# A change to a kernel

A Trainium2 kernel in Tile. Each change is traced through the code before it is run; then its result is given, and at the end why.

## The inputs

From the reference program:

~~~python
D_MODEL = 1024
BATCH = 1
SEQ = 256
DEPTH = 4
CHUNK = 64
QBLOCK = 128
ROPE_THETA = 10000.0
EPS = 1e-6
N_MIXERS = 3
N_A = (DEPTH + 2) // 3
N_B = (DEPTH + 1) // 3
N_C = DEPTH // 3
A_WIDTH = D_MODEL
CONV_WIDTH = 3
B_HEADS = 16
B_HEAD_DIM = 64
B_WIDTH = B_HEADS * B_HEAD_DIM
IDX_HEADS = 8
IDX_DIM = 64
IDX_ROPE_DIM = 32
TOPK_MAX = 256
B_IN_COLS = 4 * B_WIDTH + IDX_HEADS * IDX_DIM + IDX_DIM + IDX_HEADS
C_HEADS = 16
C_Q_LORA = 384
C_KV_LORA = 256
C_NOPE = 64
C_ROPE = 32
C_V = 64
C_QK = C_NOPE + C_ROPE
C_WIDTH = C_HEADS * C_V
C_IN_COLS = C_Q_LORA + C_KV_LORA + C_ROPE + C_WIDTH
DEPTH_2 = 2
N_MIXERS_2 = 2
EXPAND = 2
D_INNER = EXPAND * D_MODEL
POOL_WINDOWS = (2, 4, 8, 16)
N_POOL_GROUPS = len(POOL_WINDOWS)
POOL_GROUP_DIM = D_INNER // N_POOL_GROUPS
SB_HEADS = 16
SB_QK_DIM = 64
SB_V_DIM = D_INNER // SB_HEADS
SB_QK_WIDTH = SB_HEADS * SB_QK_DIM
Q_BLOCK = 128
RMS_EPS = 1e-6
N_POOL_LAYERS = (DEPTH_2 + 1) // 2
N_SB_LAYERS = DEPTH_2 // 2
def setup_inputs(seed=0):
    out = dict(first_inputs(seed))
    for name, value in second_inputs(seed + 1).items():
        if name != "x":
            out[name + "_2"] = value
    return out
def setup_inputs(seed=0):
    import zlib
    import numpy as np
    out = dict(_drawn_inputs(seed))
    spreads = {}
    factors = {'b_norm': 2.781,
     'b_q_norm': 8.0,
     'b_k_norm': 8.0,
     'c_norm': 8.0,
     'c_q_lat_norm': 8.0,
     'c_kv_lat_norm': 8.0,
     'c_q_norm': 8.0,
     'c_k_norm': 8.0,
     'norm_g_2': 4.042,
     'pool_scale_2': 7.192,
     'norm_f_2': 2.712}
    for name, (base, spread) in spreads.items():
        noise = np.random.default_rng([zlib.crc32(name.encode()), seed]).standard_normal(out[name].shape)
        drawn = base * np.exp(spread * noise) if base else spread * noise
        out[name] = __import__('jax').numpy.asarray(drawn.astype(out[name].dtype))
    for name, factor in factors.items():
        out[name] = (out[name] * factor).astype(out[name].dtype)
    return out
~~~

## The kernel

This version passes the check below. Parts that the changes do not touch are left out, as marked.

~~~python
import math
from contextlib import ExitStack
import numpy as np
import concourse.bass as bass
import concourse.tile as tile
from concourse import mybir
from concourse._compat import with_exitstack
F32 = mybir.dt.float32
F32R = mybir.dt.float32r
I32 = mybir.dt.int32
AF = mybir.ActivationFunctionType
OP = mybir.AluOpType
AX = mybir.AxisListType
P = 128
T = 256
D = 1024
EPS = 1e-6
NEG = -1.0e30
# ... lines 19 to 21 left out
def plan():
    units = []
    def full(label, name, idx, cols, k0=0, nk=8):
        units.append((label, [(name, idx, k0 + k, cols) for k in range(nk)]))
    def layer_a(j):
        for i in range(8):
            full(("ap", j, i), "a_w_in", (j,), ((1024 + 128 * i, 128), (2048 + 128 * i, 128)))
            full(("aq", j, i), "a_w_in", (j,), ((128 * i, 128), (3072 + 128 * i, 128)))
        for o in range(4):
            full(("ao", j, o), "a_w_out", (j,), ((256 * o, 256),))
    def split(label, pieces, sizes):
        at = 0
# ... lines 34 to 39 stand in the diff
        for i in range(4):
            full(("bqk"[0] + "qk"[part], i), "b_w_in", (0,), ((1024 * part + 256 * i, 256),))
    for i in range(4):
# ... lines 43 to 60 stand in the diff
    for i in range(8):
        full(("px", i), "pool_w_in_2", (0,), ((256 * i, 256),))
        full(("pz", i), "pool_w_in_2", (0,), ((2048 + 256 * i, 256),))
        if i >= 2 and i % 2 == 0:
            pgroup(i // 2 - 1)
    for h in range(2):
        for o in range(4):
            full(("po", h, o), "pool_w_out_2", (0,), ((256 * o, 256),), 8 * h)
            if h == 0 and o == 1:
                pgroup(3)
    for i in range(8):
        full(("sqk", i), "sb_w_in_2", (0,), ((128 * i, 128), (1024 + 128 * i, 128)))
    for i in range(8):
        full(("sz", i), "sb_w_in_2", (0,), ((4096 + 256 * i, 256),))
    for i in range(8):
        full(("sv", i), "sb_w_in_2", (0,), ((2048 + 256 * i, 256),))
    for h in range(2):
        for o in range(4):
            full(("so", h, o), "sb_w_out_2", (0,), ((256 * o, 256),), 8 * h)
    return units
# ... lines 81 to 94 left out
C_ID, C_VIS, C_STRICT, C_INV, C_CNT = 0, 128, 512, 896, 944
NCST = 1008
def constants():
# ... lines 98 to 100 left out
    vis = np.where(q[None, :] // 64 <= q[:, None] // 64, 0.0, NEG)
    strict = np.where(q[None, :] < q[:, None], 0.0, NEG)
    for off, m in ((C_VIS, vis), (C_STRICT, strict)):
# ... lines 104 to 111 left out
def net(ctx: ExitStack, tc: tile.TileContext, x: bass.AP, pos: bass.AP, w: bass.AP, vecs: bass.AP,
        rows: bass.AP, nfr: bass.AP, cst: bass.AP, out: bass.AP, dbg=None):
    nc = tc.nc
    V, S, G, PE = nc.vector, nc.scalar, nc.gpsimd, nc.tensor
    cp = ctx.enter_context(tc.tile_pool(name="cp", bufs=1))
    wp = ctx.enter_context(tc.tile_pool(name="wp", bufs=1))
    psp = ctx.enter_context(tc.tile_pool(name="psp", bufs=1, space=bass.MemoryType.PSUM))
    ctx.enter_context(tc.manual_schedule(engines={nc.tensor.engine, nc.sync.engine}))
    st = {"bank": 0, "lim": 8, "dma": 0, "conv": 0, "use": 0}
    def bank(name="b"):
        i = st["bank"] % st["lim"]
        st["bank"] += 1
        return psp.tile([P, 512], F32, tag=f"bank{i}", name=f"{name}_{st['bank']}")
    raws, his, los, done = {}, {}, {}, set()
    NU = len(PLAN)
    widths = [[sum(n for _, n in pc[3]) for pc in pieces] for _, pieces in PLAN]
    def load(upto):
        while st["dma"] <= min(upto, NU - 1):
            u = st["dma"]
            n = sum(widths[u])
            r = wp.tile([P, 2048], F32, tag="raw", bufs=NRAW, name=f"raw{u}")
            cuts = 4 if u < 1 else (2 if u < 2 else 1)
            for c in range(cuts):
                sl = slice(n * c // cuts, n * (c + 1) // cuts)
                nc.sync.dma_start(r[:, sl], w[u][:, sl])
            raws[u] = r
            st["dma"] += 1
    def convert_one():
        for _ in convert_steps():
            pass
    def convert_steps():
        u = st["conv"]
# ... lines 144 to 146 left out
        hi = wp.tile([P, 2048], F32R, tag="whi", bufs=NBUF, name=f"whi{u}")
# ... lines 148 to 150 left out
        st["conv"] += 1
        cuts = 4 if u < 1 else 2
        for c in range(cuts):
            sl = slice(n * c // cuts, n * (c + 1) // cuts)
            S.activation(hi[:, sl], r[:, sl], AF.Copy)
            V.tensor_tensor(lo[:, sl], r[:, sl], hi[:, sl].bitcast(F32), op=OP.subtract)
            yield
    def finish(u):
        done.add(u)
        low = st.get("low", 0)
        while low in done:
            low += 1
        st["low"] = low
        while st["conv"] < min(NU, low + NBUF):
            convert_one()
    def use(label):
        u = st["use"]
        assert PLAN[u][0] == label, (PLAN[u][0], label)
        st["use"] += 1
        offs = np.cumsum([0] + widths[u]).tolist()
        def pc(i):
            sl = slice(offs[i], offs[i + 1])
            return his[u][:, sl], los[u][:, sl]
        return u, pc
    first_in_bank = {}
    def mm3(bk, o, a, b, stop=False):
        for x_, y_ in ((a[0], b[0]), (a[0], b[1]), (a[1], b[0])):
            key = id(bk)
            new = key not in first_in_bank
            first_in_bank[key] = bk
            PE.matmul(o, x_, y_, start=new, stop=stop, skip_group_check=True)
    def mm_fm(bk, pc, rhs, ks, koff=0):
        for f in range(2):
            for k in ks:
# ... lines 185 to 192 stand in the diff
                mm3(bk, bk[:, 256 * tb:256 * tb + 256], (h[:, ts_], l[:, ts_]), pc(k - koff))
    xT = cp.tile([P, 8, T], F32, name="xT")
    vec = cp.tile([P, NVEC], F32, name="vec")
    nc.scalar.dma_start(vec, vecs)
    for c in range(4):
        nc.scalar.dma_start(xT[:, 2 * c:2 * c + 2], x[:, 2 * c:2 * c + 2])
    load(1)
    con = cp.tile([P, NCST], F32, name="con")
# ... lines 201 to 206 left out
    vis = con[:, C_VIS:C_VIS + 384]
# ... lines 208 to 215 left out
    def xtile(i, dt, name):
        return cp.tile([P, T], dt, tag=f"xhl{i}", name=f"{name}_{i}")
# ... lines 218 to 221 left out
    rinv = cp.tile([P, 2], F32, name="rinv")
    msum = cp.tile([P, 2], F32, name="msum")
    diag = cp.tile([P, 2, P], F32, name="diag")
    def xs(k):
# ... lines 226 to 228 left out
    def prep(o, gname, gi):
        for k in (2 * o, 2 * o + 1):
            g = vcol(gname, gi + k)
            xh[k] = xtile(k, F32R, f"xh{gname}{gi}")
            xl[k] = xtile(8 + k, F32R, f"xl{gname}{gi}")
            S.activation(xh[k], xT[:, k], AF.Identity, scale=g)
# ... lines 235 to 238 left out
        else:
            S.activation(sq, src, AF.Square)
            V.tensor_tensor(acc, acc, sq, op=OP.add)
    def resid(o, bk, gname, gi):
        dst = xT[:, 2 * o:2 * o + 2].rearrange("p a b -> p (a b)")
        V.tensor_tensor(dst, dst, bk, op=OP.add)
        if gname:
            prep(o, gname, gi)
    def rsqrt(dst, src, n, scale):
        V.tensor_scalar(src, src, scale, EPS, op0=OP.mult, op1=OP.add)
        G.tensor_tensor(dst, src, mhalf[:, :n], op=OP.pow)
    def norm1():
        bk = bank("ms")
        for tb in range(2):
# ... lines 253 to 255 left out
        V.tensor_scalar(msum, bk[:, 0:2], 1.0 / D, EPS, op0=OP.mult, op1=OP.add)
        G.tensor_tensor(rinv, msum, mhalf[:, 0:2], op=OP.pow)
    def norm2(square=False):
        for tb in range(2):
            V.tensor_scalar(diag[:, tb], ident, rinv[:, tb:tb + 1], None, op0=OP.mult)
        bk = bank("R")
# ... lines 262 to 270 left out
        if dbg is not None and name in dbg:
# ... lines 272 to 282 left out
    def rope_tables():
        with tc.tile_pool(name="rt", bufs=1) as rp:
# ... lines 285 to 291 left out
            V.tensor_scalar(nn, ang, 1.0 / (2.0 * math.pi), magic, op0=OP.mult, op1=OP.add)
# ... lines 293 to 296 left out
            for c in (c1, c2, c3):
                V.scalar_tensor_tensor(ang, nn, -c, ang, op0=OP.mult, op1=OP.add)
            lim = 3.1415925
            V.tensor_scalar(ang, ang, lim, -lim, op0=OP.min, op1=OP.max)
            mag = rp.tile([P, 2, 48], F32, name="mag")
            S.activation(mag, ang, AF.Abs)
            V.tensor_scalar(mag, mag, -1.0, 0.5 * math.pi, op0=OP.mult, op1=OP.add)
# ... lines 304 to 323 left out
    def rope_rot(x_, t1, t2, ct, st_, nh, half):
        V.tensor_tensor(t1, x_, ct[:, None, :].to_broadcast([P, nh, 2 * half]), op=OP.mult)
        V.tensor_tensor(t2[:, :, 0:half], x_[:, :, half:2 * half],
                        st_[:, None, 0:half].to_broadcast([P, nh, half]), op=OP.mult)
        V.tensor_tensor(t2[:, :, half:2 * half], x_[:, :, 0:half],
# ... lines 329 to 334 left out
    for _ in first:
        pass
    while st["conv"] < NBUF:
        convert_one()
    def layer_a(j, nxt, mid=None):
        with tc.tile_pool(name=f"a{j}", bufs=2) as ap:
# ... lines 341 to 343 left out
            us = [ap.tile([P, 2 + T], F32, name=f"u{i}", bufs=1) for i in range(2)]
            for u in us:
                V.memset(u[:, 0:2], 0.0)
            def post_p(i, bk):
                t1 = ap.tile([P, T], F32, name="t1")
                u = us[i % 2]
                V.tensor_tensor(t1, bk[:, 0:T], R2, op=OP.mult)
                V.tensor_tensor(u[:, 2:], bk[:, T:], t1, op=OP.mult)
                c0 = ap.tile([P, T], F32, name="c0")
                S.activation(c0, u[:, 2:], AF.Identity, scale=vcol("a_conv_w", 24 * j + 16 + i),
                             bias=vcol("a_conv_b", 8 * j + i))
                c1 = ap.tile([P, T], F32, name="c1")
                V.scalar_tensor_tensor(c1, u[:, 1:1 + T], vcol("a_conv_w", 24 * j + 8 + i), c0,
                                       op0=OP.mult, op1=OP.add)
                c2 = ap.tile([P, T], F32, name="c2")
                V.scalar_tensor_tensor(c2, u[:, 0:T], vcol("a_conv_w", 24 * j + i), c1,
                                       op0=OP.mult, op1=OP.add)
                cv[i] = c2
            def post_q(i, bk):
                bz = ap.tile([P, 512], F32, name="bz")
                V.tensor_tensor(v2(bz), v2(bk), bc2(R), op=OP.mult)
                sz = ap.tile([P, T], F32, name="sz")
                S.activation(sz, bz[:, T:], AF.Silu)
# ... lines 367 to 369 left out
                V.tensor_tensor(y2, y1, sz, op=OP.mult)
# ... lines 371 to 375 left out
            def ys(k):
                return yh[:, k], yl[:, k]
            out_fm([("ao", j, o) for o in range(4)], ys, nxt)
    def run_fm(items, post, square=False, mid=None):
        b0, b1 = bank(), bank()
        u0, p0 = use(items[0])
        mm_fm(b0, p0, xs, range(0, 6))
        u1, p1 = use(items[1])
        mm_fm(b1, p1, xs, range(0, 6))
        mm_fm(b0, p0, xs, (6, 7))
        finish(u0)
        mm_fm(b1, p1, xs, (6, 7))
        finish(u1)
        norm1()
        b2 = bank()
        u2, p2 = use(items[2])
        mm_fm(b2, p2, xs, range(8))
        norm2(square)
        for lab, bk in zip(items[:3], (b0, b1, b2)):
            post(lab, bk)
        finish(u2)
        for n, lab in enumerate(items[3:]):
# ... lines 398 to 400 left out
            u, p = use(lab)
            mm_fm(bk, p, xs, range(8))
            post(lab, bk)
            finish(u)
    def out_fm(labels, ys, nxt):
        b0, b1 = bank(), bank()
        u0, p0 = use(labels[0])
        mm_fm(b0, p0, ys, range(7))
        u1, p1 = use(labels[1])
        mm_fm(b1, p1, ys, range(7))
        mm_fm(b0, p0, ys, (7,))
        resid(0, b0, *nxt)
        finish(u0)
        mm_fm(b1, p1, ys, (7,))
        resid(1, b1, *nxt)
        finish(u1)
        for o in (2, 3):
            bk = bank()
            u, p = use(labels[o])
# ... lines 420 to 426 stand in the diff
            sm[p] = []
            for h in range(2):
                hd = 2 * p + h
                bk = bank("S")
                PE.matmul(bk[:, 0:128], qT(hd, slice(0, 128)), kT(hd, slice(0, 128)), start=True, stop=True)
                PE.matmul(bk[:, 128:384], qT(hd, slice(128, 256)), kT(hd, slice(0, 256)), start=True, stop=True)
                t = ap.tile([P, 384], F32, name="sm", bufs=3)
                for b, sl in enumerate((slice(0, 128), slice(128, 384))):
                    V.tensor_tensor_reduce(t[:, sl], bk[:, sl], bias[:, sl], 1.0, LOW, OP.add, OP.max,
                                           mx[:, 2 * b + h:2 * b + h + 1])
                sm[p].append(t)
            nb = ap.tile([P, 4], F32, name="nb")
            V.tensor_tensor(nb.rearrange("p (a b) -> p a b", a=2), mx.rearrange("p (a b) -> p a b", a=2),
                            nsc[:, :, 2 * p:2 * p + 2], op=OP.mult)
            su = ap.tile([P, 4], F32, name="su", bufs=4)
            ex[p] = []
            for h in range(2):
                hd = 2 * p + h
                e = ap.tile([P, 384], F32, name="ex", bufs=4)
                for b, sl in enumerate((slice(0, 128), slice(128, 384))):
                    c = 2 * b + h
                    S.activation(e[:, sl], sm[p][h][:, sl], AF.Exp, scale=sc[:, b, hd:hd + 1],
                                 bias=nb[:, c:c + 1], accum_out=su[:, c:c + 1])
                ex[p].append(e)
            rc[p] = su
        def t_stage(p):
            pt[p] = []
            for h in range(2):
# ... lines 455 to 463 left out
                pt[p].append(t)
        def o_stage(p):
            bk = bank("O")
            for h in range(2):
                v_ = slice(128 * p + 64 * h, 128 * p + 64 * h + 64)
                t = pt[p][h]
                PE.matmul(bk[:, 64 * h:64 * h + 64], t[:, 0:128], vt[:, 0, v_], start=True, stop=True)
                o1 = bk[:, 128 + 64 * h:128 + 64 * h + 64]
                PE.matmul(o1, t[:, 128:256], vt[:, 0, v_], start=True, stop=False)
                PE.matmul(o1, t[:, 256:384], vt[:, 1, v_], start=False, stop=True)
# ... lines 474 to 476 left out
            zs = sz[:, :, 128 * p:128 * p + 128].rearrange("p b (h d) -> p b h d", h=2)
# ... lines 478 to 480 left out
            yt[p] = ap.tile([P, 256], F32, name="yt")
            V.tensor_tensor(yt[p], bk[:, :256], zr.rearrange("p a b c -> p (a b c)"), op=OP.mult)
        def y_stage(p):
            bk = bank("Y")
            for b in range(2):
                PE.transpose(bk[:, 128 * b:128 * b + 128], yt[p][:, 128 * b:128 * b + 128], ident)
            yh = ap.tile([P, T], F32R, name="yh", bufs=8)
            yl = ap.tile([P, T], F32R, name="yl", bufs=8)
# ... lines 489 to 530 stand in the diff
            ap = pre.enter_context(tc.tile_pool(name="b1", bufs=2))
            ib = [bank("idx") for _ in range(4)]
            for i in range(3):
                u, pc = use(("bi", i))
                n0 = (0, 6, 11)[i]
                for q in range(n0, (6, 11, 16)[i]):
                    k, h = divmod(q, 2)
                    xk = xs(k)
                    for tb in range(2):
                        ts_ = slice(128 * tb, 128 * tb + 128)
                        mm3(ib[2 * tb + h], ib[2 * tb + h][:, :292], (xk[0][:, ts_], xk[1][:, ts_]), pc(q - n0))
                finish(u)
            norm1()
            idx = ap.tile([P, 2, 584], F32, name="idx", bufs=1)
            def post_idx():
                for tb in range(2):
                    for h in range(2):
                        S.activation(idx[:, tb, 292 * h:292 * h + 292], ib[2 * tb + h][:, :292], AF.Identity,
                                     scale=rinv[:, tb:tb + 1])
                wi = ap.tile([P, 2, 8], F32, name="wi", bufs=1)
                V.tensor_scalar(wi, idx[:, :, 576:584], 8.0 ** -0.5 * 64.0 ** -0.5, None, op0=OP.mult)
                for tb in range(2):
                    v = idx[:, tb, 0:576].rearrange("p (h d) -> p h d", h=9)[:, :, 0:32]
                    t1 = ap.tile([P, 9, 32], F32, name="it1", bufs=1)
                    t2 = ap.tile([P, 9, 32], F32, name="it2", bufs=1)
                    rope_rot(v, t1, t2, ci_t[:, tb], si_t[:, tb], 9, 16)
                    V.tensor_tensor(v, t1, t2, op=OP.add)
# ... lines 558 to 577 left out
            def idx_scores(heads, wi):
                for h in heads:
                    bk = bank("idx_s")
                    r = slice(64 * (h % 2), 64 * (h % 2) + 64)
# ... lines 582 to 585 left out
                    src = vis if h == 0 else score[(h + 1) % 2]
                    for b, sl in enumerate((slice(0, 128), slice(128, 384))):
                        V.scalar_tensor_tensor(score[h % 2][:, sl], rel[:, sl], wi[:, b, h:h + 1], src[:, sl],
                                               op0=OP.mult, op1=OP.add)
            bias = bp.tile([P, 384], F32, name="bias", bufs=1)
            wk = ap.tile([P, 384], F32, name="wk", bufs=1)
            m8 = [ap.tile([P, 8], F32, name=f"m8{b}", bufs=2) for b in range(2)]
            def topk(r):
                for b, sl in enumerate((slice(0, 128), slice(128, 384))):
                    m = ap.tile([P, 8], F32, name=f"mx8{b}")
                    src = score[1] if r == 0 else wk
                    V.max(m, src[:, sl])
                    V.match_replace(wk[:, sl], m, src[:, sl], LOW)
            def topk_bias():
                V.tensor_tensor(bias, wk, score[1], op=OP.is_equal)
                V.tensor_scalar(bias, bias, NEG, None, op0=OP.mult)
            qT = bp.tile([P, 8, T], F32, name="qT", bufs=1)
            kT = bp.tile([P, 8, T], F32, name="kT", bufs=1)
            sz = bp.tile([P, 2, D], F32, name="szb", bufs=1)
            scq = bp.tile([P, 2, 16], F32, name="scq", bufs=1)
            nscq = bp.tile([P, 2, 16], F32, name="nscq", bufs=1)
            qr = {}
            def post_qk(part, i, bk):
                t = ap.tile([P, 2, 4, 64], F32, name="qs", bufs=2)
                for tb in range(2):
                    S.activation(t[:, tb].rearrange("p h d -> p (h d)"), bk[:, 256 * tb:256 * tb + 256],
                                 AF.Identity, scale=rinv[:, tb:tb + 1])
# ... lines 613 to 615 left out
                V.tensor_reduce(ms, s_.rearrange("p (h d) -> p h d", d=64), axis=AX.X, op=OP.add)
                rk = ap.tile([P, 8], F32, name="rk")
                rsqrt(rk, ms, 8, 1.0 / 64)
                if part == 0:
                    for t_, f in ((scq, 0.125), (nscq, -0.125)):
# ... lines 621 to 623 left out
                c_t, s_t = (cq_t, sq_t) if part == 0 else (ck_t, sk_t)
                for tb in range(2):
                    t1 = ap.tile([P, 4, 64], F32, name="r1")
                    t2 = ap.tile([P, 4, 64], F32, name="r2")
                    rope_rot(t[:, tb], t1, t2, c_t[:, tb], s_t[:, tb], 4, 32)
                    V.tensor_tensor(o[:, tb], t1, t2, op=OP.add)
                if part == 1:
                    V.tensor_tensor(o.rearrange("p a h d -> p (a h) d"), o.rearrange("p a h d -> p (a h) d"),
                                    rk[:, :, None].to_broadcast([P, 8, 64]), op=OP.mult)
                qr[part, i] = o
            def qk_transpose(part, i):
                bk = bank("qkT")
                o = qr.pop((part, i))
                for c in range(2):
                    for tb in range(2):
                        PE.transpose(bk[:, 256 * c + 128 * tb:256 * c + 128 * tb + 128],
                                     o[:, tb, 2 * c:2 * c + 2].rearrange("p h d -> p (h d)"), ident)
                dst = (qT if part == 0 else kT)[:, 2 * i:2 * i + 2].rearrange("p a b -> p (a b)")
                S.activation(dst, bk, AF.Copy)
            def post_z(i, bk):
                for tb in range(2):
                    S.activation(sz[:, tb, 256 * i:256 * i + 256], bk[:, 256 * tb:256 * tb + 256], AF.Silu,
                                 scale=rinv[:, tb:tb + 1])
            def post_v(i, bk):
                for tb in range(2):
                    S.activation(vt[:, tb, 256 * i:256 * i + 256], bk[:, 256 * tb:256 * tb + 256], AF.Identity,
                                 scale=rinv[:, tb:tb + 1])
            def proj(lab, post, *a):
                bk = bank(lab[0])
                u, pc = use(lab)
                mm_tm(bk, pc, xs, range(8))
                post(*a, bk)
                finish(u)
            u, pc = use(("bq", 0))
            bq0 = bank("bq")
            mm_tm(bq0, pc, xs, range(8))
            wi = post_idx()
            post_qk(0, 0, bq0)
            finish(u)
            proj(("bq", 1), post_qk, 0, 1)
            idx_transpose()
            proj(("bq", 2), post_qk, 0, 2)
            qk_transpose(0, 0)
            idx_scores(range(0, 4), wi)
            proj(("bq", 3), post_qk, 0, 3)
            qk_transpose(0, 1)
            idx_scores(range(4, 8), wi)
            proj(("bk", 0), post_qk, 1, 0)
            qk_transpose(0, 2)
            topk(0)
            proj(("bk", 1), post_qk, 1, 1)
            qk_transpose(0, 3)
            topk(1)
            proj(("bk", 2), post_qk, 1, 2)
            qk_transpose(1, 0)
            topk(2)
            proj(("bk", 3), post_qk, 1, 3)
            qk_transpose(1, 1)
            topk(3)
            proj(("bz", 0), post_z, 0)
            qk_transpose(1, 2)
            topk(4)
            proj(("bz", 1), post_z, 1)
            qk_transpose(1, 3)
            topk(5)
            proj(("bz", 2), post_z, 2)
            topk(6)
            topk(7)
            topk_bias()
            proj(("bz", 3), post_z, 3)
# ... lines 694 to 714 stand in the diff
    def layer_c(nxt):
        with tc.tile_pool(name="c", bufs=1) as bp:
            pre = ExitStack()
            ap = pre.enter_context(tc.tile_pool(name="c1", bufs=2))
            qT = bp.tile([P, 16, T], F32, name="qTc")
            kT = []
            sz = bp.tile([P, 2, D], F32, name="szc")
            scq = bp.tile([P, 2, 16], F32, name="scqc")
            nscq = bp.tile([P, 2, 16], F32, name="nscqc")
            lms = bp.tile([P, 3, 2], F32, name="lms")
            lrs = bp.tile([P, 2, 2], F32, name="lrs")
            ib = [bank("lat") for _ in range(4)]
            for i in range(3):
                u, pc = use(("ci", i))
                n0 = (0, 6, 11)[i]
                for q in range(n0, (6, 11, 16)[i]):
                    k, h = divmod(q, 2)
                    xk = xs(k)
                    for tb in range(2):
                        ts_ = slice(128 * tb, 128 * tb + 128)
                        mm3(ib[2 * tb + h], ib[2 * tb + h][:, :336], (xk[0][:, ts_], xk[1][:, ts_]), pc(q - n0))
                finish(u)
# ... lines 737 to 739 left out
            def post_lat():
                for tb in range(2):
                    for h in range(2):
                        S.activation(lat[:, tb, 336 * h:336 * h + 336], ib[2 * tb + h][:, :336], AF.Identity,
                                     scale=rinv[:, tb:tb + 1])
                for tb in range(2):
                    for i, (a, b) in enumerate(((0, 384), (384, 640), (640, 672))):
                        S.activation(scr[:, :b - a], lat[:, tb, a:b], AF.Square, accum_out=lms[:, i, tb:tb + 1])
                for i, n in ((0, 384), (1, 256)):
                    rsqrt(lrs[:, i], lms[:, i], 2, 1.0 / n)
            lh, ll = [], []
            def lat_transpose():
                for c in range(5):
# ... lines 753 to 760 stand in the diff
                    lh.append(h_)
                    ll.append(l_)
            krr = ap.tile([P, 2, 1, 32], F32, name="krr", bufs=1)
            def kr_rope():
                for tb in range(2):
                    t1 = ap.tile([P, 1, 32], F32, name="kr1")
                    t2 = ap.tile([P, 1, 32], F32, name="kr2")
                    rope_rot(lat[:, tb, None, 640:672], t1, t2, ckr_t[:, tb], skr_t[:, tb], 1, 16)
                    V.tensor_tensor(krr[:, tb], t1, t2, op=OP.add)
            def post_z(i, bk):
                for tb in range(2):
                    S.activation(sz[:, tb, 256 * i:256 * i + 256], bk[:, 256 * tb:256 * tb + 256], AF.Silu,
                                 scale=rinv[:, tb:tb + 1])
            def proj(lab, post, *a):
                bk = bank(lab[0])
                u, pc = use(lab)
                mm_tm(bk, pc, xs, range(8))
                post(*a, bk)
                finish(u)
            qo, ko = {}, {}
            def post_uq(c, bks):
                t = ap.tile([P, 2, 4, 96], F32, name="uq")
                for tb in range(2):
                    S.activation(t[:, tb].rearrange("p h d -> p (h d)"), bks[tb][:, :384], AF.Identity,
                                 scale=lrs[:, 0, tb:tb + 1])
                s_ = ap.tile([P, 768], F32, name="uqs", tag="sqs", bufs=1)
                S.activation(s_, t.rearrange("p a h d -> p (a h d)"), AF.Square)
                ms = ap.tile([P, 8], F32, name="msq")
                V.tensor_reduce(ms, s_.rearrange("p (h d) -> p h d", d=96), axis=AX.X, op=OP.add)
                rq = ap.tile([P, 8], F32, name="rq")
                rsqrt(rq, ms, 8, 1.0 / 96)
# ... lines 792 to 798 stand in the diff
                    for a, b in ((0, 16), (16, 0)):
                        V.tensor_tensor(t2[:, :, a:a + 16], t[:, tb, :, 64 + b:80 + b],
                                        sgq_t[:, tb, None, a:a + 16].to_broadcast([P, 4, 16]), op=OP.mult)
                    V.tensor_tensor(o[:, tb, :, 64:96], o[:, tb, :, 64:96], t2, op=OP.add)
                qo[c] = o
            def head_transpose(src, h, evac):
                bk = bank("hT")
                for a in range(2):
# ... lines 807 to 810 left out
            def q_transpose(c):
                for h in (0, 2):
                    def evac(bk, h=h):
                        S.activation(qT[:96, 4 * c + h:4 * c + h + 2].rearrange("p a b -> p (a b)"), bk[:96], AF.Copy)
                    head_transpose(lambda hh, tb: qo[c][:, tb, hh], h, evac)
            def post_k(c, bks):
                kn = ap.tile([P, 2, 8, 64], F32, name="kn", bufs=1)
                for tb in range(2):
                    S.activation(kn[:, tb].rearrange("p h d -> p (h d)"), bks[tb], AF.Identity,
                                 scale=lrs[:, 1, tb:tb + 1])
# ... lines 821 to 823 left out
                V.tensor_reduce(ms.rearrange("p a b -> p (a b)"), s_.rearrange("p (h d) -> p h d", d=64),
                                axis=AX.X, op=OP.add)
                for tb in range(2):
                    V.tensor_scalar(ms[:, tb], ms[:, tb], lms[:, 2, tb:tb + 1], None, op0=OP.add)
# ... lines 828 to 836 left out
            def k_transpose(c, h):
                def evac(bk):
                    for a in range(2):
                        dst = kT[8 * c + h + a][:96]
                        if a == 0:
                            S.activation(dst, bk[:96, 0:256], AF.Copy)
                        else:
                            V.tensor_copy(dst, bk[:96, 256:512])
                head_transpose(lambda hh, tb: ko[c][:, tb, hh], h, evac)
            def lat_mm(bks, w_, lk, pc):
                for tb in range(2):
                    ts_ = slice(128 * tb, 128 * tb + 128)
                    for i, k in enumerate(lk):
                        mm3(bks[tb], bks[tb][:, :w_], (lh[k][:, ts_], ll[k][:, ts_]), pc(i))
            bz0 = bank("cz")
            u, pc = use(("cz", 0))
            mm_tm(bz0, pc, xs, range(8))
# ... lines 854 to 912 stand in the diff
    def layer_pool(nxt):
        with tc.tile_pool(name="pl", bufs=2) as ap:
            us = [ap.tile([P, 2, 16 + T], F32, name=f"pu{i}", bufs=1) for i in range(2)]
            ss = [ap.tile([P, 2, 16 + T], F32, name=f"psum{i}", bufs=1) for i in range(2)]
            for t in us + ss:
                V.memset(t[:, :, 0:16], 0.0)
            gh, gl, gz = {}, {}, {}
            yy = {}
            def post_x(i, bk):
# ... lines 922 to 926 left out
                u = us[i % 2]
                V.tensor_tensor(u[:, :, 16:], v2(bk), bc2(R), op=OP.mult)
                src = u
                for d in range(g + 1):
                    s_ = ss[d % 2]
                    o = 1 << d
                    V.tensor_tensor(s_[:, :, 16:], src[:, :, 16:], src[:, :, 16 - o:16 + T - o], op=OP.add)
# ... lines 934 to 942 left out
            def post_z(i, bk):
# ... lines 944 to 947 left out
            def group(g):
                u, pc = use(("pg", g))
                for c in range(2):
                    bk = bank("pg")
                    for f in range(2):
                        for k in range(4):
                            wh, wl = pc(k)
                            fs = slice(256 * c + 128 * f, 256 * c + 128 * f + 128)
                            mm3(bk, bk[:, 256 * f:256 * f + 256], (wh[:, fs], wl[:, fs]), (gh[g][:, k], gl[g][:, k]))
                    for f in range(2):
# ... lines 958 to 965 left out
                        yy[i] = (yh, yl)
                finish(u)
            def post(lab, bk):
                (post_x if lab[0] == "px" else post_z)(lab[1], bk)
            run_fm([("px", 0), ("pz", 0), ("px", 1), ("pz", 1)], post)
            for i in range(2, 8):
                for n in ("px", "pz"):
                    bk = bank(n)
                    u, pc = use((n, i))
                    mm_fm(bk, pc, xs, range(8))
                    post((n, i), bk)
                    finish(u)
# ... lines 978 to 980 left out
            for h in range(2):
                for o in range(4):
                    if h == 0:
                        ob[o] = bank("po")
                    u, pc = use(("po", h, o))
                    mm_fm(ob[o], pc, lambda k: yy[k], range(8 * h, 8 * h + 8), 8 * h)
                    if h == 1:
                        resid(o, ob[o], *nxt)
                    finish(u)
                    if h == 0 and o == 1:
                        group(3)
    def layer_sb():
        with tc.tile_pool(name="sb", bufs=2) as ap:
            qk = ap.tile([P, 8, 2, T], F32, name="qk", bufs=1)
            sz = [ap.tile([P, T], F32, name=f"sz{h}", tag=f"sz{h}", bufs=1) for h in range(16)]
            yh, yl, hT = {}, {}, {}
            vt = ap.tile([P, 2, 2 * D], F32, name="vts", bufs=1)
            nf = ap.tile([P, D], F32, name="nf", bufs=1)
            nc.scalar.dma_start(nf, bass.AP(tensor=nfr.tensor, offset=nfr.offset, ap=[[0, P], [1, D]]))
            def post(lab, bk):
# ... lines 1001 to 1003 left out
                else:
                    for c in range(2):
                        z = sz[2 * i + c]
                        V.tensor_tensor(z, bk[:, 256 * c:256 * c + 256], R, op=OP.mult)
                        st["silu"] = S.activation(z, z, AF.Silu)
            run_fm([("sqk", i) for i in range(8)] + [("sz", i) for i in range(8)], post)
            zm, e_, cs, at = {}, {}, {}, {}
            def a_stage(h):
                bk = bank("S")
                r = slice(64 * (h % 2), 64 * (h % 2) + 64)
# ... lines 1014 to 1017 left out
                V.scalar_tensor_tensor(zm[h], bk[:, :384], 0.125, strict, op0=OP.mult, op1=OP.add)
                e = e_[h] = ap.tile([P, 384], F32, name="e")
                if h == 0:
                    with tc.issue_after(st["silu"].ins):
# ... lines 1022 to 1026 left out
                S.activation(e, e, AF.Exp, scale=-1.0)
                S.activation(e, e, AF.Ln, bias=ones[:, 0:1])
            def b_stage(h):
                e = e_[h]
                V.scalar_tensor_tensor(e, zm[h], 0.0, e, op0=OP.max, op1=OP.add)
                c = cs[h] = ap.tile([P, 384], F32, name="cs", bufs=3)
                V.tensor_tensor_scan(c[:, 127::-1], e[:, 127::-1], zero[:, 0:128], 0.0, OP.add, OP.add)
                V.tensor_tensor_scan(c[:, 383:127:-1], e[:, 383:127:-1], zero, 0.0, OP.add, OP.add)
# ... lines 1035 to 1040 left out
                at[h] = ap.tile([P, 384], F32, name="at")
                S.activation(at[h], bk[:, :384], AF.Copy)
            def o_stage(h):
                bk = bank("O")
                v_ = slice(128 * h, 128 * h + 128)
                PE.matmul(bk[:, 0:256], vt[:, 0, v_], at[h][:, 0:256], start=True, stop=False)
                PE.matmul(bk[:, 128:256], vt[:, 1, v_], at[h][:, 256:384], start=False, stop=True)
                y = ap.tile([P, T], F32, name="ysb")
                V.tensor_tensor(y, bk[:, :T], sz[h], op=OP.mult)
                yh[h] = ap.tile([P, T], F32R, name=f"yhs{h}", tag=f"sz{h}", bufs=1)
                yl[h] = ap.tile([P, T], F32R, name=f"yls{h}", bufs=1) if h < 8 else xtile(h - 8, F32R, "yls")
                S.activation(yh[h], y, AF.Copy)
                V.tensor_tensor(yl[h], y, yh[h].bitcast(F32), op=OP.subtract)
            def v_unit(i):
                bk = bank("sv")
                u, pc = use(("sv", i))
                mm_tm(bk, pc, xs, range(8))
                for tb in range(2):
                    S.activation(vt[:, tb, 256 * i:256 * i + 256], bk[:, 256 * tb:256 * tb + 256], AF.Identity,
                                 scale=rinv[:, tb:tb + 1])
                finish(u)
            def h_token(c):
# ... lines 1063 to 1067 left out
                for tb in range(2):
                    hT[2 * c + tb] = xtile(8 + 2 * c + tb, F32, "hT")
# ... lines 1070 to 1073 left out
            def out_unit(h, o):
                if h == 0:
                    ob[o] = psp.tile([P, 512], F32, tag=f"bank{4 + o}", name=f"so{o}")
                u, pc = use(("so", h, o))
                mm_tm(ob[o], pc, lambda k: (yh[k], yl[k]), range(8 * h, 8 * h + 8), 8 * h)
                finish(u)
            for t in range(19):
                if t == 8:
                    st["lim"] = 4
# ... lines 1083 to 1096 left out
            for o in range(4):
                out_unit(1, o)
                cs_ = slice(256 * o, 256 * o + 256)
                for tb in range(2):
                    f = fin[:, tb, cs_]
                    V.tensor_tensor(f, ob[o][:, 256 * tb:256 * tb + 256], hT[2 * o + tb], op=OP.add)
# ... lines 1103 to 1105 left out
            V.tensor_reduce(msum, ssum, axis=AX.X, op=OP.add)
            rsqrt(rinv, msum, 2, 1.0 / D)
            for tb in range(2):
                for c in range(2):
                    f = fin[:, tb, 512 * c:512 * c + 512]
                    if c == 0:
                        S.activation(f, f, AF.Identity, scale=rinv[:, tb:tb + 1])
# ... lines 1113 to 1132 left out
    for u, (_, pieces) in enumerate(PLAN):
        at = 0
# ... lines 1135 to 1156 left out
~~~

## The check

Each version is built for the chip and then run in the instruction-level simulator with its race detector on. The run must end, and the outputs must be finite and agree with the reference within bounds. A version can fail by a data race, a semaphore race, a deadlock, NaN or inf, wrong values, a read of memory that it has not written, or a refusal by the build. The simulator fills memory that was never written with NaN and refuses most reads of bytes that still belong to an earlier tile. Tile gives a tile its slot at its first write; tiles of one tag take their slots in the order in which the code first writes them, while other ready work may be reordered; a deadlock over slots is found when the kernel is built.

## Change 1, to the kernel above

~~~diff
--- before.py
+++ after.py
@@ -34,6 +34,9 @@
         for i, n in enumerate(sizes):
             units.append(((label, i), pieces[at:at + n]))
             at += n
+    def out_split(label, name):
+        split(label, [(name, (0,), k, ((0, 768),)) for k in range(8)], (2, 2, 2, 2))
+        full((label, 4), name, (0,), ((768, 256),))
     layer_a(0)
     split("bi", [("b_w_in", (0,), k, ((4096 + 292 * h, 292),)) for k in range(8) for h in range(2)], (6, 5, 5))
     for part in range(2):
@@ -43,18 +46,20 @@
         full(("bz", i), "b_w_in", (0,), ((3072 + 256 * i, 256),))
     for i in range(4):
         full(("bv", i), "b_w_in", (0,), ((2048 + 256 * i, 256),))
-    for o in range(4):
-        full(("bo", o), "b_w_out", (0,), ((256 * o, 256),))
+    out_split("bo", "b_w_out")
+    units.insert(len(units) - 5, units.pop(len(units) - 6))
     split("ci", [("c_w_in", (0,), k, ((336 * h, 336),)) for k in range(8) for h in range(2)], (6, 5, 5))
-    for i in range(4):
+    def cz(i):
         full(("cz", i), "c_w_in", (0,), ((672 + 256 * i, 256),))
-    split("cq", [("c_w_uq", (0,), k, ((384 * c, 384),)) for c in range(4) for k in range(3)], (4, 4, 4))
-    for part in range(2):
+    def cq(i):
+        units.append((("cq", i), [("c_w_uq", (0,), k, ((384 * i, 384),)) for k in range(3)]))
+    def ckv(part):
         units.append((("ckv", part), [
             ("c_w_ukv", (0,), k, tuple((128 * h + 64 * part, 64) for h in range(8 * c, 8 * c + 8)))
             for c in range(2) for k in range(2)]))
-    for o in range(4):
-        full(("co", o), "c_w_out", (0,), ((256 * o, 256),))
+    for f, i in ((cz, 0), (cz, 1), (ckv, 0), (cq, 0), (cq, 1), (cz, 2), (cq, 2), (cq, 3), (cz, 3), (ckv, 1)):
+        f(i)
+    out_split("co", "c_w_out")
     layer_a(1)
     def pgroup(g):
         units.append((("pg", g), [("pool_w_2", (0, g), k, ((0, 512),)) for k in range(4)]))
@@ -185,8 +190,8 @@
                 wh, wl = pc(k - koff)
                 fs = slice(128 * f, 128 * f + 128)
                 mm3(bk, bk[:, 256 * f:256 * f + 256], (wh[:, fs], wl[:, fs]), rhs(k))
-    def mm_tm(bk, pc, lhs, ks, koff=0):
-        for tb in range(2):
+    def mm_tm(bk, pc, lhs, ks, koff=0, tbs=(0, 1)):
+        for tb in tbs:
             for k in ks:
                 h, l = lhs(k)
                 ts_ = slice(128 * tb, 128 * tb + 128)
@@ -420,7 +425,7 @@
             mm_fm(bk, p, ys, range(8))
             resid(o, bk, *nxt)
             finish(u)
-    def attention(ap, qT, kT, dk, sc, nsc, bias, vt, sz, fill, after):
+    def attention(ap, qT, kT, sc, nsc, bias, vt, sz, fill, after, step):
         sm, ex, rc, pt, yt = {}, {}, {}, {}, {}
         def s_stage(p):
             mx = ap.tile([P, 4], F32, name="mx")
@@ -489,42 +494,45 @@
             S.activation(yh, bk[:, :T], AF.Copy)
             V.tensor_tensor(yl, bk[:, :T], yh.bitcast(F32), op=OP.subtract)
             after(p, yh, yl)
-        for t in range(11):
+        for t in range(12):
             if t < 8:
                 s_stage(t)
             fill(t)
             if 0 <= t - 1 < 8:
                 t_stage(t - 1)
+            if 0 <= t - 4 < 8:
+                step(t - 4)
             if 0 <= t - 2 < 8:
                 o_stage(t - 2)
             if 0 <= t - 3 < 8:
                 y_stage(t - 3)
     def out_pairs(label, nxt):
         yy, acc_b, us = {}, {}, {}
-        def ys(k):
-            return yy[k]
-        def start():
-            for o in range(2):
-                acc_b[o] = psp.tile([P, 512], F32, tag=f"bank{6 + o}", name=f"out{o}")
-                us[o] = use((label, o))
         def after(p, yh, yl):
             yy[p] = (yh, yl)
         def step(p):
-            for o in range(2):
-                mm_fm(acc_b[o], us[o][1], ys, (p,))
+            if p == 0:
+                for o in range(3):
+                    acc_b[o] = psp.tile([P, 512], F32, tag=f"bank{5 + o}", name=f"out{o}")
+            if p % 2 == 0:
+                us[p // 2] = use((label, p // 2))
+            u, pc = us[p // 2]
+            wh, wl = pc(p % 2)
+            for o in range(3):
+                for f in range(2):
+                    fs = slice(256 * o + 128 * f, 256 * o + 128 * f + 128)
+                    mm3(acc_b[o], acc_b[o][:, 256 * f:256 * f + 256], (wh[:, fs], wl[:, fs]), yy[p])
                 if p == 7:
                     resid(o, acc_b[o], *nxt)
-                    finish(us[o][0])
+            if p % 2 == 1:
+                finish(u)
         def rest():
-            for o in (2, 3):
-                bk = bank()
-                u, p = use((label, o))
-                mm_fm(bk, p, ys, range(8))
-                resid(o, bk, *nxt)
-                finish(u)
-        return start, after, step, rest
-    def rope_mix(dst, t1, t2):
-        V.tensor_tensor(dst, t1, t2, op=OP.add)
+            bk = bank()
+            u, pc = use((label, 4))
+            mm_fm(bk, pc, lambda k: yy[k], range(8))
+            resid(3, bk, *nxt)
+            finish(u)
+        return after, step, rest
     def layer_b(nxt):
         with tc.tile_pool(name="b", bufs=1) as bp:
             pre = ExitStack()
@@ -694,21 +702,24 @@
             pre.close()
             ap = pre.enter_context(tc.tile_pool(name="b2", bufs=2))
             vt = ap.tile([P, 2, D], F32, name="vt", bufs=1)
-            start, after, step, rest = out_pairs("bo", nxt)
-            st["lim"] = 6
+            after, step, rest = out_pairs("bo", nxt)
+            st["lim"] = 5
+            halves = {}
+            def v_half(i, tb):
+                if tb == 0:
+                    halves[i] = (bank("bv"), use(("bv", i)))
+                bk, (u, pc) = halves[i]
+                mm_tm(bk, pc, xs, range(8), tbs=(tb,))
+                if tb == 1:
+                    post_v(i, bk)
+                    finish(u)
             def fill(t):
-                if t in (0, 2, 4, 6):
-                    proj(("bv", t // 2), post_v, t // 2)
-                if t == 7:
-                    start()
-                if t >= 7:
-                    for p in {7: (0, 1, 2), 8: (3, 4), 9: (5,), 10: (6,)}[t]:
-                        step(p)
+                for i, tb in {0: ((0, 0), (0, 1)), 1: ((1, 0),), 2: ((1, 1),), 3: ((2, 0),), 4: ((2, 1),),
+                              5: ((3, 0),), 6: ((3, 1),)}.get(t, ()):
+                    v_half(i, tb)
             attention(ap, lambda h, sl: qT[64 * (h % 2):64 * (h % 2) + 64, h // 2, sl],
-                      lambda h, sl: kT[64 * (h % 2):64 * (h % 2) + 64, h // 2, sl], 64, scq, nscq, bias,
-                      vt, sz, fill, after)
-            st["lim"] = 6
-            step(7)
+                      lambda h, sl: kT[64 * (h % 2):64 * (h % 2) + 64, h // 2, sl], scq, nscq, bias,
+                      vt, sz, fill, after, step)
             rest()
             st["lim"] = 8
             pre.close()
@@ -753,8 +764,8 @@
                     bk = bank("latT")
                     for tb in range(2):
                         PE.transpose(bk[:, 128 * tb:128 * tb + 128], lat[:, tb, 128 * c:128 * c + 128], ident)
-                    h_ = ap.tile([P, T], F32R, name=f"lh{c}", bufs=1)
-                    l_ = ap.tile([P, T], F32R, name=f"ll{c}", bufs=1)
+                    h_ = (ap if c < 3 else bp).tile([P, T], F32R, name=f"lh{c}", bufs=1)
+                    l_ = (ap if c < 3 else bp).tile([P, T], F32R, name=f"ll{c}", bufs=1)
                     g = vcol("c_q_lat_norm", c) if c < 3 else vcol("c_kv_lat_norm", c - 3)
                     S.activation(h_, bk[:, :T], AF.Identity, scale=g)
                     V.scalar_tensor_tensor(l_, bk[:, :T], g, h_.bitcast(F32), op0=OP.mult, op1=OP.subtract)
@@ -792,7 +803,7 @@
                 for t_, f in ((scq, 96.0 ** -0.5), (nscq, -(96.0 ** -0.5))):
                     V.tensor_scalar(t_[:, :, 4 * c:4 * c + 4], rq.rearrange("p (a b) -> p a b", a=2), f, None,
                                     op0=OP.mult)
-                o = ap.tile([P, 2, 4, 96], F32, name="uqo")
+                o = ap.tile([P, 2, 4, 96], F32, name="uqo", bufs=3)
                 for tb in range(2):
                     t2 = ap.tile([P, 4, 32], F32, name="uq2")
                     V.tensor_tensor(o[:, tb], t[:, tb], gq_t[:, tb, None, :].to_broadcast([P, 4, 96]), op=OP.mult)
@@ -854,59 +865,56 @@
             post_lat()
             post_z(0, bz0)
             finish(u)
-            proj(("cz", 1), post_z, 1)
             lat_transpose()
             kr_rope()
-            proj(("cz", 2), post_z, 2)
-            proj(("cz", 3), post_z, 3)
-            kT += [xtile(i, F32, "kTc") for i in range(16)]
-            us = {}
-            def uq_piece(q):
-                if q // 4 not in us:
-                    us[q // 4] = use(("cq", q // 4))
-                return us[q // 4][1](q % 4)
-            for c in range(4):
+            proj(("cz", 1), post_z, 1)
+            def uq(c):
                 bks = [bank("uq") for _ in range(2)]
-                lat_mm(bks, 384, (0, 1, 2), lambda i, c=c: uq_piece(3 * c + i))
+                u, pc = use(("cq", c))
+                lat_mm(bks, 384, (0, 1, 2), pc)
                 post_uq(c, bks)
-                if c:
-                    finish(us[c - 1][0])
-                if c >= 1:
-                    q_transpose(c - 1)
+                finish(u)
             u, pc = use(("ckv", 0))
             for c in range(2):
                 bks = [bank("ukv") for _ in range(2)]
                 lat_mm(bks, 512, (3, 4), lambda i, c=c: pc(2 * c + i))
                 post_k(c, bks)
-                if c == 0:
-                    q_transpose(3)
             finish(u)
-            for c in range(2):
-                for h in (0, 2, 4, 6):
-                    k_transpose(c, h)
-            u, pc = use(("ckv", 1))
-            vb = []
-            for c in range(2):
-                bks = [bank("ukv") for _ in range(2)]
-                lat_mm(bks, 512, (3, 4), lambda i, c=c: pc(2 * c + i))
-                vb.append(bks)
+            uq(0)
+            uq(1)
+            proj(("cz", 2), post_z, 2)
+            uq(2)
+            q_transpose(0)
+            uq(3)
+            q_transpose(1)
+            proj(("cz", 3), post_z, 3)
+            kT += [xtile(i, F32, "kTc") for i in range(16)]
+            for h in (0, 2, 4, 6):
+                k_transpose(0, h)
+            for h in (0, 2, 4, 6):
+                k_transpose(1, h)
+            q_transpose(2)
+            q_transpose(3)
             pre.close()
             ap = pre.enter_context(tc.tile_pool(name="c2", bufs=2))
             vt = ap.tile([P, 2, D], F32, name="vt", bufs=1)
-            for c in range(2):
-                for tb in range(2):
-                    S.activation(vt[:, tb, 512 * c:512 * c + 512], vb[c][tb], AF.Identity, scale=lrs[:, 1, tb:tb + 1])
-            finish(u)
-            start, after, step, rest = out_pairs("co", nxt)
-            st["lim"] = 6
+            after, step, rest = out_pairs("co", nxt)
+            st["lim"] = 5
+            vu = []
             def fill(t):
-                if t == 3:
-                    start()
-                if t >= 4:
-                    step(t - 4)
-            attention(ap, lambda h, sl: qT[:96, h, sl], lambda h, sl: kT[h][:96, sl], 96, scq, nscq, vis,
-                      vt, sz, fill, after)
-            step(7)
+                if t in (0, 1):
+                    if t == 0:
+                        vu.append(use(("ckv", 1)))
+                    u, pc = vu[0]
+                    bks = [bank("ukv") for _ in range(2)]
+                    lat_mm(bks, 512, (3, 4), lambda i, c=t: pc(2 * c + i))
+                    for tb in range(2):
+                        S.activation(vt[:, tb, 512 * t:512 * t + 512], bks[tb], AF.Identity,
+                                     scale=lrs[:, 1, tb:tb + 1])
+                    if t == 1:
+                        finish(u)
+            attention(ap, lambda h, sl: qT[:96, h, sl], lambda h, sl: kT[h][:96, sl], scq, nscq, vis,
+                      vt, sz, fill, after, step)
             rest()
             st["lim"] = 8
             pre.close()
~~~

### Trace

1. The diff in order.
 - `out_split` and the `units.insert(... units.pop ...)` line change the unit order for bo. `cz`, `cq` and `ckv` become helpers called in a new order, and co uses `out_split`.
 - `mm_tm` gains `tbs`.
 - `attention` loses `dk`, gains `step`, and runs 12 trips, with `step(t - 4)` placed between `t_stage` and `o_stage`.
 - `out_pairs` accumulates three outputs in tags bank5 to bank7 from 768-column pieces. `rest` does output 3.
 - Layer b sets `st["lim"] = 5` and splits each v unit into halves run on different trips.
 - Layer c puts `lh3`, `lh4`, `ll3` and `ll4` in `bp`, gives `uqo` 3 buffers, reorders the projections and moves the second ckv unit into `fill`.

2. Does the pop/insert give the order that `use` asserts? Let N be the length after `out_split`. Entry N-6 is bv3, N-5 to N-2 are bo0 to bo3, and N-1 is bo4. The first argument is evaluated before the pop, so it is N-5. After the pop bo0 sits at N-6 and bo1 at N-5, and the insertion at N-5 gives bv2, bo0, bv3, bo1, bo2, bo3, bo4. The code uses bv0 at t=0, bv1 at t=1, bv2 at t=3, bo0 at t=4 (`step(0)`), bv3 at t=5, bo1 at t=6, bo2 at t=8, bo3 at t=10, and bo4 in `rest`. The two lists agree.

3. Layer c's unit order. The plan gives cz0, cz1, ckv0, cq0, cq1, cz2, cq2, cq3, cz3, ckv1, co0 to co4. The code uses cz0, `proj(("cz", 1)...)`, ckv0, uq(0), uq(1), cz2, uq(2), uq(3), cz3, and ckv1 in `fill(0)`, then co0 at t=4. These match. Widths per unit are 2*768=1536, 8*256=2048, 3*384=1152 and 4*512=2048, all within the 2048 columns of `raw` and `whi`.

4. Are weight units held too long? At t=5 bv3 is used before `step(1)` finishes bo0, so two units are open together. `run_fm` likewise has `use(items[1])` before `finish(u0)`, so two converted units can already be open at once. bv3 finishes at t=6, after bo0, and `low` advances in order. This closes.

5. Are v and y ready in time? `o_stage(p)` runs at t=p+2 and needs v unit p//2. Unit 0 is complete at t=0 and read at t=2. Unit 1 is complete at t=2 and read at t=4. Unit 2 is complete at t=4 and read at t=6, and unit 3 is complete at t=6 and read at t=8. `yy[p]` is made at t=p+3 and `step(p)` runs at t=p+4. Both `yh` and `yl` have 8 buffers.

6. Accumulation flags. `mm3` sets `start` only on a bank's first matmul, and `first_in_bank[key] = bk` keeps the tile alive so the id stays unique. The PSUM page of the Trainium skill says that `first_mm` clears the bits of the whole bank over the written quadrants. The later column halves therefore overwrite on their first write and then add. Each output tile `[:, 256 * f:256 * f + 256]` and each v half behaves this way. Values hold.

7. Do the split v halves survive the bank rotation? `bank()` picks `st["bank"] % st["lim"]` with lim 5, so the fifth call after any given call takes the same tag. Each tag has one buffer (`psp` has `bufs=1`). `v_half(i, 0)` takes a bank. The bank is written again and then read by `post_v` only in `v_half(i, 1)`, one trip later.
 - bv0: both halves run in `fill(0)`, with no call between them.
 - bv1: taken in `fill(1)` as call k. `t_stage(0)` follows, with no O or Y stage at t=1. At t=2 `s_stage(2)` takes two. With one bank per head in `t_stage` that is four calls, k+1 to k+4, and `fill(2)` then finishes bv1. It fits exactly.
 - bv2: taken in `fill(3)` as call k. Next come `t_stage(2)`, `o_stage(1)` with `bank("O")`, `y_stage(0)` with `bank("Y")`, and at t=4 `s_stage(4)` with `bank("S")` twice. Only then does `fill(4)` run the second half.

8. The body of `t_stage` is left out, so its count needs care. It must turn `ex` into the transposed `pt`. Two 384-column fp32 results make 768 columns, more than the 512 of one bank, so one bank per head is the natural reading. The chip has eight banks and tags bank0 to bank7 take them all, so its PSUM must come from these tags. With two calls the sequence is T k+1, T k+2, O k+3, Y k+4, S k+5, so head 0's S tile takes bv2's tag. With a single call it is T k+1, O k+2, Y k+3, S k+4, S k+5, and head 1's S tile takes it. Either count collides. Only a `t_stage` that never advanced the counter would escape.

9. Can the S matmul go ahead, or the second bv2 half come first? The S tile's first write needs bv2's slot. That slot is free only after bv2's last accessor, `S.activation(vt[:, tb, ...], bk[...])` in `post_v`. That activation is traced in `fill(4)` and needs the tb=1 matmuls of the same trip. `tc.manual_schedule(engines={nc.tensor.engine, nc.sync.engine})` names the tensor engine, so its instructions keep written order and the S matmul stands before the tb=1 matmuls. The S matmul waits for `post_v`, `post_v` waits for the tb=1 matmuls, and those wait behind the S matmul. This is a cycle.

10. Did the earlier code have it? There `proj(("bv", t // 2), ...)` took, filled and evacuated its bank in one place, with lim 6. No rotated bank was held across `s_stage`. The change brings in both the hold and the smaller ring. bv3 (t=5 to t=6) repeats the same collision.

11. Layer c's rotation. `fill(0)` and `fill(1)` take two banks each and evacuate them at once, with no hold across stages. bank5 to bank7 are first written at t=4, after earlier users of those tags in program order have been evacuated. Nothing stands there.

12. Layer c's buffers. Outputs 0, 1 and 2 of `uqo` are live before `q_transpose(0)`, and output 3 comes after it, so three buffers suffice. `lh3` and `lh4` are in `bp` and outlive `pre.close()`, so the late ckv1 reads are sound. `lh0` to `lh2` are last read by uq(3), before the close. `kTc` takes the `xhl` slots after cz3, the last read of `xs` in that layer. The SBUF total cannot be formed from the printed lines. Growth is about 4 KiB from the `bp` tiles, offset in c1, plus 3 KiB for `uqo`.

13. Weighing. Unit order, readiness, flags and lifetimes hold. The bank ring of layer b does not: bv2's bank is asked for again by an S tile of trip 4 before its second half is written. The in-order tensor queue makes this certain if `t_stage` takes at least one rotating bank. The forecast is a deadlock over PSUM slots, found at build. The remaining doubt is the unseen body of `t_stage` and how strictly the manual schedule holds order.

Verdict before the run: it deadlocks (chance of passing: 7 in 100).

### Result

The version deadlocked.

~~~text
DeadlockException: Deadlock detected!
Tile whi41_3198 (needed by I-3200, InstActivation from kernel.py::160) is waiting for a slot of tag 'whi' of pool 'wp' (bufs=4); all of that tag's slots are held by whi37_2762, whi38_2835, whi39_2921, whi40_3036.
Tile raw44_3335 (needed by I-3336, InstDMACopy from kernel.py::141) is waiting for a slot of tag 'raw' of pool 'wp' (bufs=3); all of that tag's slots are held by raw41_2919, raw42_3034, raw43_3196.
Tile S_79_3149 (needed by I-3150, InstMatmult from kernel.py::436) is waiting for a slot of tag 'bank3' of pool 'psp' (bufs=1); all of that tag's slots are held by bv_74_3090.
If the tiles on a line above must be live at the same time, raise bufs= for their tag or give some of them another tag.
  line 1161, in kernel: with tile.TileContext(nc) as tc:
~~~

## Trying a fix

Steps 7 to 9 found this: `S_79` waits for `bank3`, held by `bv_74`, bv2's tile, five calls earlier in the ring; the calls between fit a two-call `t_stage`. The `whi41` and `raw44` lines follow. Each half needs its own bank, evacuated in its own trip; bv1 and bv3 are mended alike.

~~~diff
--- before.py
+++ after.py
@@ -653,8 +653,7 @@
                     S.activation(sz[:, tb, 256 * i:256 * i + 256], bk[:, 256 * tb:256 * tb + 256], AF.Silu,
                                  scale=rinv[:, tb:tb + 1])
-            def post_v(i, bk):
-                for tb in range(2):
-                    S.activation(vt[:, tb, 256 * i:256 * i + 256], bk[:, 256 * tb:256 * tb + 256], AF.Identity,
-                                 scale=rinv[:, tb:tb + 1])
+            def post_v(i, tb, bk):
+                S.activation(vt[:, tb, 256 * i:256 * i + 256], bk[:, 256 * tb:256 * tb + 256], AF.Identity,
+                             scale=rinv[:, tb:tb + 1])
             def proj(lab, post, *a):
                 bk = bank(lab[0])
@@ -708,9 +707,10 @@
             def v_half(i, tb):
                 if tb == 0:
-                    halves[i] = (bank("bv"), use(("bv", i)))
-                bk, (u, pc) = halves[i]
+                    halves[i] = use(("bv", i))
+                bk = bank("bv")
+                u, pc = halves[i]
                 mm_tm(bk, pc, xs, range(8), tbs=(tb,))
+                post_v(i, tb, bk)
                 if tb == 1:
-                    post_v(i, bk)
                     finish(u)
             def fill(t):
~~~

No v bank stays open past its own call of `v_half`, so an S tile taken later waits only for an evacuation whose matmuls already stand before it. Each activation reads only the 256 columns that its half wrote. The added `bank` calls shift the ring but hold nothing across stages, and no SBUF is added. The remaining risk is a second fault hidden behind the first, in layer c's space or in left-out lines; it looks small. Chance of passing: 87 in 100.

The patched version passed the check.

The pass confirms that the fault is cured for this check; the patched version was not run on a chip. It orders nothing beyond need and keeps the split halves, the ring of five and the late ckv unit, giving up only one `bank` call more per v unit. "bv1 and bv3 are mended alike" is loose for bv1, whose count in step 7 "fits exactly". "Each half needs its own bank" is too strict: with a two-call `t_stage`, a shared bank would also fit if its second half stood before the S tiles of the next trip. No further place needs mending.

## Why change 1 failed

The deciding rule is that a one-buffer tag's slot stays held until its tile's last access, while tensor instructions keep the order in which they are written. The first half comes from `bufs=1` and the release of tiles, the second from `manual_schedule`. Before the change, `proj(("bv", t // 2), ...)` filled and evacuated the whole bank within one call, so no later S tile could come between.

On a chip. The build stops while the instructions are being ordered, so no program exists and nothing reaches a chip.

The trace in hindsight. The forecast was right, and steps 7 to 9 decided it. Step 8 rested on the left-out body of `t_stage`. The distance between the call numbers in the names does not settle its count: the blocked tile is the fifth call after bv2's bank whether `t_stage` takes one bank or two. The result rules out none, since nothing would then collide at bv2, and three or more, since bv1 would then have blocked first. The need of one bank per head for 768 columns makes two the likely count, and head 0's S tile the one blocked. The result also settles the doubt in step 13: the manual schedule holds the written order strictly enough for the cycle of step 9. Step 1 is loose on bv0, whose two halves both run in trip 0, as step 7 has it. Step 10's second collision, at bv3, has the same arithmetic but was not reached, since the build stopped at bv2. The patched version has neither, because no v bank outlives its own `v_half` call.

To carry over. When a PSUM tile from a rotating ring of one-buffer tags is filled over several pipeline trips, count the ring calls after the tile's own and before the last matmul that its evacuation needs. If the count reaches the ring size while the tensor order is fixed, the later tile waits on matmuls written behind it.
